# A change to a kernel

A Trainium2 kernel in raw Bass. Each change is traced through the code before it is run; then its result is given, and at the end why.

## The inputs

From the reference program:

~~~python
D_MODEL = 2048
BATCH = 1
SEQ = 512
DEPTH = 1
GRID_W = 64
CTX_LEN = 256
HEAD_DIM = 128
RMS_EPS = 1e-6
N_BRANCH = 4
BRANCH_W = 512
NA_HEADS = 4
NA_WIN_R = 8
NA_WIN_C = 16
NA_QBLOCK = 16
NA_KBLOCK = 32
NA_W = NA_HEADS * HEAD_DIM
SSD_HEADS = 8
SSD_HEAD_DIM = 64
SSD_GROUPS = 2
SSD_STATE = 128
SSD_CONV = 5
SSD_CHUNK = 128
SSD_W = SSD_HEADS * SSD_HEAD_DIM
SSD_XBC_W = SSD_W + 2 * SSD_GROUPS * SSD_STATE
SSD_DT_W = 2 * SSD_HEADS
GQA_HEADS = 4
GQA_KV_HEADS = 2
GQA_W = GQA_HEADS * HEAD_DIM
GQA_KV_W = GQA_KV_HEADS * HEAD_DIM
GQA_QBLOCK = 128
ROPE_THETA = 10000.0
FNET_GROUPS = 4
FNET_GROUP_DIM = 128
FNET_W = FNET_GROUPS * FNET_GROUP_DIM
PROJ_SPLITS = (NA_W, NA_W, NA_W, SSD_W, SSD_XBC_W, SSD_DT_W, GQA_W, GQA_KV_W, GQA_KV_W, FNET_W, N_BRANCH * D_MODEL)
PROJ_W = sum(PROJ_SPLITS)
N_EXPERTS = 16
EXPERT_FF = D_MODEL // 2
CAPACITY_FACTOR = 2
kernel_name = 'hybrid_gated_parallel_mixers_ec_moe_dit'
~~~

The reference program's inputs, by name, type and shape:

~~~text
x: float32 [1, 512, 2048]
c: float32 [1, 2048]
ctx: float32 [1, 256, 2048]
c_ctx: float32 [2048]
w_ada: float32 [1, 2048, 12288]
b_ada: float32 [1, 12288]
norm_mix: float32 [1, 2048]
norm_ffn: float32 [1, 2048]
w_in: float32 [1, 2048, 12816]
na_rpb: float32 [1, 4, 15, 31]
ssd_conv_w: float32 [1, 5, 1024]
ssd_conv_b: float32 [1, 1024]
ssd_a_log: float32 [1, 2, 8]
ssd_dt_bias: float32 [1, 2, 8]
ssd_d: float32 [1, 8]
ssd_norm: float32 [1, 512]
gqa_q_norm: float32 [1, 128]
gqa_k_norm: float32 [1, 128]
w_branch: float32 [1, 4, 512, 2048]
w_out: float32 [1, 2048, 2048]
w_router: float32 [1, 2048, 16]
moe_w_gate: float32 [1, 16, 2048, 1024]
moe_w_up: float32 [1, 16, 2048, 1024]
moe_w_down: float32 [1, 16, 1024, 2048]
final_norm: float32 [2048]
~~~

## The kernel

This version passes the check below. Parts that the changes do not touch are left out, as marked.

~~~python
from contextlib import ExitStack
import numpy as np
import concourse.bass as bass
from concourse import mybir
F32 = mybir.dt.float32
F32R = mybir.dt.float32r
ACT = mybir.ActivationFunctionType
ALU = mybir.AluOpType
AX = mybir.AxisListType
P = 128
D = 2048
N = 512
NCTX = 256
NT = N // P
NTA = (N + NCTX) // P
NA_ALL = N + NCTX
KT = D // P
GRID_W = 64
NA_R, NA_C = 8, 16
HEADS = 4
HD = 128
SH = 8
SHD = 64
BW = 512
NB = 4
# ... lines 26 to 30 left out
SCALE = HD ** -0.5
# ... lines 32 to 35 left out
K_ID, K_ONE, K_TU, K_TL, K_MF, K_MB, K_NAM, K_IOTA, K_SEL, K_EPS, K_W = (
# ... lines 37 to 39 left out
class Steps:
    def __init__(self, engine, sem):
        self.engine, self.sem, self.n = engine, sem, 0
    def done(self, instruction):
        instruction.then_inc(self.sem, 1)
        self.n += 1
    def wait(self):
        self.engine.wait_ge(self.sem, self.n)
def build_layer(nc, a, out):
    with ExitStack() as ctx:
        base = (nc.sbuf_base + 63) // 64 * 64
        def at(name, offset, shape, dtype=F32):
            return nc.alloc_sbuf_tensor_at(name, shape, dtype, offset=base + offset)
        def sem(name):
            return ctx.enter_context(nc.semaphore(name))
        M_RING, M_HT, M_OT, M_YT, M_X, M_K = 0, 65536, 114688, 147456, 180224, 205120
        RING = at("ring", M_RING, [P, SLOTS, KT, SW])
        HT = at("hT", M_HT, [P, KT, N])
        HTC = at("hT_ctx", M_HT + 32768, [P, KT, NCTX])
        OT = at("oT", M_OT, [P, NB, NB, N])
        YT = at("yT", M_YT, [P, KT, N])
        CST = at("cst", M_K, [P, K_W])
# ... lines 62 to 65 left out
        PS = ctx.enter_context(nc.psum_tensor("ps", [P, 8, 512], F32))
        ident = CST[:, K_ID:K_ID + P]
        ones = CST[:, K_ONE:K_ONE + P]
# ... lines 69 to 71 left out
        eps = CST[:, K_EPS:K_EPS + 1]
# ... lines 73 to 80 left out
        MODA = SM0[:, 80:112].rearrange("p (k l) -> p k l", l=2)
        S0 = M_OT + 16384
        XB = at("xb", S0, [P, 2, 776])
        UL = at("u_lat", S0 + 6208, [P, 8, N])
        UC = at("u_ctx", S0 + 22592, [P, 6, NCTX])
        XTOK = at("x_tok", S0 + 28736, [P, NTA, 512])
        BTOK = at("b_tok", S0 + 41024, [P, NTA, 256])
        HF = at("h_f", S0 + 47168, [P, NT, 512])
# ... lines 89 to 95 stand in the diff
        Z = at("z", M_OT, [P, NT, 512])
        SMY = at("small_y", S0 + 6208 - 256, [P, 16])
        dtv, dts, da, ncum, tcum, ecum, etot, wx = (
# ... lines 99 to 125 stand in the diff
        WADA = at("w_ada_sb", M_RING + 49152, [P, KT, P])
        HLO = at("h_lo", M_HT, [P, KT, N], F32R)
        hi_parts = [at("h_hi0", M_HT + 32768, [P, 8, N], F32R), at("h_hi1", M_RING + 57344, [P, 4, N], F32R),
                    at("h_hi2", M_X + 16384, [P, 4, N], F32R)]
        HHI = [hi_parts[0][:, k, :] for k in range(8)] + [hi_parts[1 + k // 4][:, k % 4, :] for k in range(8)]
        WB = at("w_branch_sb", M_X, [P, 2, NB, P])
# ... lines 132 to 174 left out
        groups = []
        for name, c0, mode in chunks:
            load = len(stream)
# ... lines 178 to 186 left out
        for g, gr in enumerate(groups):
            gr["n"] = g
        ada_read, proj_done = sem("ada_read"), sem("proj_done")
        freed = [(ada_read, n + 1) for n in range(ADA1)]
        for load in range(ADA1, len(stream)):
            users = [g["n"] + 1 for g in groups if g["load"] == load or (g["mode"] == "R" and g["load"] == load - 1)]
            freed.append((proj_done, max(users)))
        filled = [sem(f"ring_filled{s}") for s in range(SLOTS)]
        def slot_filled(eng, load):
            eng.wait_ge(filled[load % SLOTS], 16 * (load // SLOTS + 1))
        cst_in, x_in, dtw_zero = sem("cst_in"), [sem("x_in0"), sem("x_in1")], sem("dtw_zero")
        rms_ss, rms_sd, rms_rs, turned, turned_act, turned_dve = (
# ... lines 199 to 205 stand in the diff
            sem("ada_evac"), sem("ada_col"), sem("mod_set"), sem("mod_lat"), sem("mod_ctx"))
        arrive = sem("arrive")
        evac = [sem("evac0"), sem("evac1")]
        conv_tap, conv_done, u_set = sem("conv_tap"), sem("conv_done"), sem("u_set")
        tok_T, tok_x, tok_b = sem("tok_T"), sem("tok_x"), sem("tok_b")
        dt_ps, dt_t, dt_tok, dt_v, dt_act, dt_dve = (
            sem("dt_ps"), sem("dt_t"), sem("dt_tok"), sem("dt_v"), sem("dt_act"), sem("dt_dve"))
        cum_ps, cum_dve, cum_exp, wx_set = sem("cum_ps"), sem("cum_dve"), sem("cum_exp"), sem("wx_set")
        xw_set, st_ps, st_dve = sem("xw_set"), sem("st_ps"), sem("st_dve")
        datri_set, seg_ps, seg_dve, seg_exp, lf_set, m_dve, y_ps, y_dve, y_act, yT_ps, yT_set = (
# ... lines 216 to 221 stand in the diff
        raw_in, ada_in = [sem("raw_in0"), sem("raw_in1")], sem("ada_in")
        gate_ps, gate_set, br_ps, gated, yt_add, ada_tap, ada_ps, stage_set, yt_zero, w_hi, w_lo, hh_hi, hh_lo = (
            sem(n) for n in ("gate_ps", "gate_set", "br_ps", "gated", "yt_add", "ada_tap", "ada_ps",
                             "stage_set", "yt_zero", "w_hi", "w_lo", "hh_hi", "hh_lo"))
        wo_hi, wo_lo, wo_read, y_hi, y_lo = (
            sem("wo_hi"), sem("wo_lo"), sem("wo_read"), sem("y_hi"), sem("y_lo"))
# ... lines 228 to 230 left out
        wr_zero, r_part, r_copy, r_log, r_dve, r_exp, aT_ps, topk, posT_ps, pos_set = (
            sem(n) for n in ("wr_zero", "r_part", "r_copy", "r_log", "r_dve", "r_exp", "aT_ps", "topk", "posT_ps",
                             "pos_set"))
        moe_read, psel_set, pg_set, xs_ps, xs_act, xs_dve, xst_ps, xst_act, xst_dve = (
            sem(n) for n in ("moe_read", "psel_set", "pg_set", "xs_ps", "xs_act", "xs_dve", "xst_ps", "xst_act", "xst_dve"))
        silu_set, hid_set, hidT_ps, hidT_act, hidT_dve, pgt_ps, pgt_set, ye_set, sc_ps, acc_set = (
# ... lines 237 to 242 stand in the diff
        ring6 = [RING[:, s, :, :] for s in range(SLOTS)] + [RING4[:, s, :, :] for s in range(2)]
        RD = 6
        NL = 24
        w_out_v = a["w_out"].rearrange("(k p) n -> p k n", p=P)
        att_scores, att_raw, att_mx, att_exp, att_stat, att_pn, att_pT, att_pT_dve, att_pT_act, att_pv, att_out = (
            sem(n) for n in ("att_scores", "att_raw", "att_mx", "att_exp", "att_stat", "att_pn", "att_pT", "att_pT_dve",
                             "att_pT_act", "att_pv", "att_out"))
        bias_in, bias_set = sem("bias_in"), sem("bias_set")
# ... lines 251 to 255 left out
        gqa = Attention(GQT, GKT, GKV, lambda h: h // 2, ATTG, None, 2, 0)
        na = Attention(NQT, NKT, NV, lambda h: h, ATTN, NBIAS, 0, 1)
        def v_block(at_, kt, h):
            kv = at_.kv_of(h)
            return GKV[:, kt, 256 + kv * HD:256 + (kv + 1) * HD] if at_ is gqa else NV[:, kt, kv * HD:(kv + 1) * HD]
        rounds = {"n": {}}
        def meet(eng, who):
            k = rounds["n"][who] = rounds["n"].get(who, 0) + 1
            eng.drain().then_inc(arrive, 1)
            eng.wait_ge(arrive, 4 * k)
        def token_cols(k, t):
            src, o = (HT, t * P) if t < NT else (HTC, (t - NT) * P)
            return src[:, k:min(k + 4, KT), o:o + P]
        proj_of = lambda *names: [g for g in groups if g["name"] in names]
        block = ctx.enter_context(nc.Block())
        @block.sync
        def _(sp):
            sp.dma_start(CST[:, :], a["cst"]).then_inc(cst_in, 16)
# ... lines 274 to 279 stand in the diff
            sp.wait_ge(proj_done, len(groups))
            sp.sem_inc(w_lo, 2)
            wbr = a["w_branch"].rearrange("i (k p) n -> p i k n", p=P)
            badr = a["b_ada"].rearrange("(a n) -> a n", a=1)
            with sp.Fori(0, NB) as i:
                with sp.Fori(0, 8) as q:
                    for k in range(2):
# ... lines 287 to 289 left out
                        sp.wait_ge(br_ps, n + 1)
                        sp.dma_start(WB[:, k, :, :], wbr[:, bass.ds(i, 1), :, bass.ds((2 * q + k) * P, P)].rearrange(
                            "p i k n -> p (i k) n")).then_inc(wb_in[k], 16)
                        sp.wait_ge(ada_tap, 16 * n + 16)
                        sp.dma_start(WADA[:, :, :], w_ada[:, :, bass.ds(n * P + 2 * D, P)]).then_inc(ada_in, 16)
# ... lines 295 to 301 stand in the diff
                    sp.wait_ge(wo_read, n - 1)
                sp.dma_start(ORAW[:, n % 2, :, :], w_out_v[:, 8 * half:8 * half + 8, c * 512:(c + 1) * 512]).then_inc(raw_in[n % 2], 16)
                if n == 1:
                    sp.dma_start(XN[:, :, :], a["x"].rearrange("(t p) d -> p t d", p=P)).then_inc(rows_in, 16)
# ... lines 306 to 316 left out
            with sp.Fori(0, E // 2) as m:
                for l in range(NL):
                    pos = l % RD
                    dst = ring6[pos].rearrange("p a b -> p (a b)")
                    if l < 16:
                        g = l % 8
                        src = (wg, wu)[l // 8][:, bass.ds(2 * m, 2), 2 * g:2 * g + 2, :]
                        dst = dst.rearrange("p (e k n) -> p e k n", e=2, k=2)
                    else:
                        src = wd[:, bass.ds(2 * m, 2), l - 16, :]
# ... lines 327 to 336 left out
        def _(pe):
# ... lines 338 to 363 left out
            def project(gs):
                for gr in gs:
                    g = gr["n"]
                    slot_filled(pe, gr["load"])
                    if gr["mode"] == "R":
                        slot_filled(pe, gr["load"] + 1)
                    if g >= 2:
                        pe.wait_ge(evac[g % 2], g // 2)
                    s = gr["load"] % SLOTS
                    for k in range(KT):
                        if g == 0:
                            pe.wait_ge(mod_lat, k + 1)
                        if g == 1:
                            pe.wait_ge(mod_ctx, k + 1)
                        if gr["mode"] == "T":
                            w = RING[:, s, k, gr["col"]:gr["col"] + P]
                            x = HTC[:, k, :] if gr["ctx"] else HT[:, k, :]
                            o = PS[:, g % 2, 0:NCTX] if gr["ctx"] else PS[:, g % 2, :]
                            mm = pe.matmul(o, w, x, start=k == 0, stop=k == KT - 1)
                        else:
                            o = PS[:, g % 2, :].rearrange("p (a b) -> p a b", a=2)
                            mm = pe.matmul(o, token_cols(k, gr["t"])[:, 0, :], RING[:, s:s + 2, k, :],
                                           start=k == 0, stop=k == KT - 1)
                    mm.then_inc(proj_done, 1)
# ... lines 388 to 401 left out
            for t in range(NTA):
# ... lines 403 to 405 left out
                src, o = (UL, t * P) if t < NT else (UC, (t - NT) * P)
                for b in range(4):
                    pe.transpose(PS[:, 2 + t % 2, b * P:(b + 1) * P], src[:, b, o:o + P], ident)
# ... lines 409 to 418 stand in the diff
            for n, (i, d, t) in enumerate(steps):
                pe.wait_ge(xw_set, n + 1)
                if i:
                    pe.wait_ge(st_dve, 2 * n - 4 if i > 1 else n - 1)
                for g in range(2):
# ... lines 424 to 462 stand in the diff
                    if n >= 2:
# ... lines 464 to 469 stand in the diff
                    pe.wait_ge(fn_set, g - 1)
                for t in range(NT):
                    for c in range(2):
# ... lines 473 to 482 stand in the diff
                        if n >= 2:
                            pe.wait_ge(att_exp, s.u + n - 1)
                        q = s.q[:, h, t * P:(t + 1) * P]
# ... lines 486 to 512 stand in the diff
                    pe.wait_ge(g_Tset, h)
                for t in range(NT):
# ... lines 515 to 520 stand in the diff
                    mm = pe.transpose(PS[:, 4 + t // 4, (t % 4) * P:(t % 4 + 1) * P], GKV[:, t, g * HD:(g + 1) * HD], ident)
# ... lines 522 to 532 stand in the diff
            pe.wait_ge(hh_lo, KT)
            with pe.Fori(0, NB) as i:
                with pe.Fori(0, 8) as q:
# ... lines 536 to 559 left out
            for n in range(8):
                c, half = divmod(n, 2)
                pe.wait_ge(wo_lo, 2 * n + 2)
                for t in range(NT):
# ... lines 564 to 566 left out
                    for k in range(8):
                        kk = 8 * half + k
                        hi, lo = YHI[:, kk, t * P:(t + 1) * P], YLO[:, kk, t * P:(t + 1) * P]
                        first, last = half == 0 and k == 0, half == 1 and k == 7
# ... lines 571 to 679 left out
        def _(act):
# ... lines 681 to 698 left out
            for k in range(KT):
                act.activation(HTC[:, k, :], HTC[:, k, :], ACT.Identity, bias=MOD[:, 0, k, 1:2],
                               scale=MODA[:, k, 1:2]).then_inc(mod_ctx, 1)
# ... lines 702 to 709 left out
            for n, gr in enumerate(pieces):
# ... lines 711 to 714 left out
                src = PS[:, gr["n"] % 2, 0:w]
# ... lines 716 to 720 left out
            act.copy(DTT[:, 0:N], PS[:, 2, :]).then_inc(dt_t, 1)
            act.copy(DTT[:, N:], PS[:, 3, 0:NCTX]).then_inc(dt_t, 1)
            for gr in proj_of("z"):
                act.wait_ge(proj_done, gr["n"] + 1)
                act.activation(Z[:, gr["t"], :], PS[:, gr["n"] % 2, :], ACT.Silu).then_inc(evac[gr["n"] % 2], 1)
# ... lines 726 to 731 stand in the diff
            act.wait_ge(dt_act, 2)
# ... lines 733 to 754 stand in the diff
                    if gr["n"] % 2 == parity:
# ... lines 756 to 804 stand in the diff
                                else NKT[:, gr["b"], N:] if gr["ctx"] else NKT[:, gr["b"], 0:N])
            evacuate(act, act.copy, proj_of("naq", "nak", "nav"), 0, ndest)
            meet(act, "act")
            attend(na)
            meet(act, "act")
            act.sem_inc(gate_set, 2)
            act.sem_inc(stage_set, 2)
            for k in range(2):
                act.sem_inc(stage_out[k], 16)
            for k in range(KT):
                act.copy(HHI[k], HT[:, k, :]).then_inc(hh_hi, 1)
# ... lines 816 to 876 left out
        def _(dve):
# ... lines 878 to 903 left out
            for n, gr in enumerate(pieces):
# ... lines 905 to 908 left out
                for tap in range(5):
                    wcol = COL[:, Q_CW + 5 * b + tap:Q_CW + 5 * b + tap + 1]
                    src = XB[:, n % 2, o + tap:o + tap + w]
# ... lines 912 to 950 left out
            st = Steps(dve, st_dve)
            v3 = lambda ap: ap.rearrange("p (h c) -> p h c", c=SHD)
# ... lines 953 to 964 left out
            assert st.n == 18
            sg, mm_, yy = Steps(dve, seg_dve), Steps(dve, m_dve), Steps(dve, y_dve)
            for t in range(NT):
                dve.wait_ge(seg_ps, t + 1)
                if t:
# ... lines 970 to 976 stand in the diff
                mm_.done(tt(LSEG[:, 8:16, :], LSEG[:, 8:16, :], bj(dts, 1).to_broadcast([P, SH, P]), ALU.mult))
                mm_.wait()
                dve.wait_ge(lf_set, t + 1)
                mm_.done(tt(LSEG[:, 0:8, :], LSEG[:, 0:8, :], LSEG[:, 8:16, :], ALU.add))
                mm_.wait()
                mm_.done(tt(LSEG[:, 0:8, :].rearrange("p (g e) l -> p g e l", g=2),
                            LSEG[:, 0:8, :].rearrange("p (g e) l -> p g e l", g=2),
                            PS[:, 7, 0:256].rearrange("p (g l) -> p g l", g=2).unsqueeze(2).to_broadcast([P, 2, 4, P]), ALU.mult))
                dve.wait_ge(y_ps, t + 1)
# ... lines 986 to 997 stand in the diff
                yy.wait()
                yy.done(tt(T0, T0, Z[:, t, :], ALU.mult))
                dve.wait_ge(y_act, 3 * t + 3)
                yy.done(dve.reciprocal(m0[:, t, 2:4], m0[:, t, 0:2]))
                yy.wait()
# ... lines 1003 to 1008 left out
                dve.tensor_copy(OT[:, 1, :, t * P:(t + 1) * P], PS[:, 7, :].rearrange("p (a b) -> p a b", a=4)).then_inc(yT_set, 1)
            meet(dve, "dve")
            def evacuate(gs, parity, dest):
                for gr in gs:
                    if gr["n"] % 2 == parity:
# ... lines 1014 to 1031 stand in the diff
            v.wait()
            dve.tensor_reduce(SMG[:, 0:16], q16(SQ[:, :, :]), AX.X, ALU.add).then_inc(g_ms, 1)
            dve.wait_ge(g_sqk, 1)
            dve.tensor_reduce(SMG[:, 16:28], q16(SQK[:, :, :]), AX.X, ALU.add).then_inc(g_ms, 1)
            dve.wait_ge(g_sd, 1)
            dve.reciprocal(SMG[:, 32:60], SMG[:, 32:60]).then_inc(g_rs, 1)
            dve.wait_ge(g_rs, 1)
            v.done(tt(q16(GQR[:, :, :]), q16(GQR[:, :, :]), SMG[:, 32:48].unsqueeze(2).to_broadcast([P, 16, HD]), ALU.mult))
# ... lines 1040 to 1046 stand in the diff
                dve.tensor_copy(GQT[:, h, :], PS[:, 2, :]).then_inc(g_Tset, 1)
# ... lines 1048 to 1085 stand in the diff
                            dve.wait_ge(att_pv, s.h + h)
                        dve.tensor_copy(s.pt[:, 0:4, t * P:(t + 1) * P],
                                        PS[:, 4, :].rearrange("p (a b) -> p a b", a=4)).then_inc(att_pT_dve, 1)
            attend(gqa)
            meet(dve, "dve")
            ndest = lambda gr: (NV[:, gr["t"], :] if gr["mode"] == "R" else NQT[:, gr["b"], :] if gr["name"] == "naq"
                                else NKT[:, gr["b"], N:] if gr["ctx"] else NKT[:, gr["b"], 0:N])
            evacuate(proj_of("naq", "nak", "nav"), 1, ndest)
            meet(dve, "dve")
            attend(na)
            meet(dve, "dve")
            dve.sem_inc(ada_tap, 16)
            dve.sem_inc(gated, 2)
            for k in range(KT):
                dve.wait_ge(hh_hi, k + 1)
                tt(HLO[:, k, :], HT[:, k, :], HHI[k].bitcast(F32), ALU.subtract).then_inc(hh_lo, 1)
# ... lines 1102 to 1245 left out
        def _(pool):
            tt = pool.tensor_tensor
            pool.memset(CSILP[:, :, :], 0.0).then_inc(pads_zero, 1)
            for t in range(NTA):
                if t >= 2:
                    pool.wait_ge(turned, t - 1)
                src = a["x"][t * P:(t + 1) * P, :] if t < NT else a["ctx"][(t - NT) * P:(t - NT + 1) * P, :]
# ... lines 1253 to 1259 left out
            v3 = lambda ap: ap.rearrange("p (h c) -> p h c", c=SHD)
# ... lines 1261 to 1268 left out
            for t in range(NT):
                if t:
                    pool.wait_ge(seg_ps, t)
                for d, tri in enumerate((triu, tril)):
                    tt(DATRI[:, 8 * d:8 * d + 8, :], tri.unsqueeze(1).to_broadcast([P, SH, P]),
                       da[:, t, 8 * d:8 * d + 8].unsqueeze(2).to_broadcast([P, SH, P]), ALU.mult).then_inc(datri_set, 1)
                pool.wait_ge(seg_exp, 2 * t + 1)
                tt(LSEG[:, 0:8, :], LSEG[:, 0:8, :], dts[:, t, 0:8].unsqueeze(2).to_broadcast([P, SH, P]),
# ... lines 1277 to 1288 stand in the diff
            pool.wait_ge(g_rs, 1)
            k3 = kraw.rearrange("p t (h c) -> p t h c", c=HD)
            rk = SMG[:, 48:60].rearrange("p (t h) -> p t h", h=2).unsqueeze(3).to_broadcast([P, NTA, 2, HD])
            v.done(tt(k3, k3, rk, ALU.mult))
            v.wait()
            for h in range(2):
# ... lines 1295 to 1311 stand in the diff
                for k in range(2):
                    n = 2 * q + k
                    pool.wait_ge(raw_in[k], 16 * q + 16)
                    pool.wait_ge(br_ps, n + 1)
                    tt(WHI[:, k, :, :], RAW[:, k, :, :], ones.unsqueeze(1).to_broadcast([P, KT, P]),
# ... lines 1317 to 1347 left out
def constants():
# ... lines 1349 to 1364 left out
    dft_c = np.concatenate([np.cos(k), np.sin(k)], 1).astype(np.float32)
    k = (np.outer(np.arange(N), np.arange(N)) % N) * (2 * np.pi / N)
    cs = np.stack([np.cos(k), -np.sin(k)], 1) / np.sqrt(N * P)
    dft_n = cs.reshape(NT, P, 2 * N).transpose(1, 0, 2).reshape(P, -1).astype(np.float32)
# ... lines 1369 to 1372 left out
    rope = np.stack([np.cos(ang), np.sin(ang)], 1).astype(np.float32)
    rope = rope.reshape(NT, P, 128).transpose(1, 0, 2).reshape(P, -1)
# ... lines 1375 to 1387 left out
    rpb_win = np.stack([rpb[:, :, 63 - c:127 - c] for c in range(GRID_W)])
# ... lines 1389 to 1403 left out
~~~

## The check

Each version is built for the chip and then run in the instruction-level simulator with its race detector on. The run must end, and the outputs must be finite and agree with the reference within bounds. A version can fail by a data race, a semaphore race, a deadlock, NaN or inf, wrong values, a read of memory that it has not written, or a refusal by the build. The simulator fills memory that was never written with NaN and refuses most reads of bytes that still belong to an earlier tile.

## Change 1, to the kernel above

~~~diff
--- before.py
+++ after.py
@@ -89,7 +89,8 @@
         HB = at("h_b", S0 + 55360, [P, NT, 512])
         SM = at("small_ssd", S0, [P, 12, NTA * 16])
         LSEG = at("l_seg", S0 + 63552, [P, 16, P])
-        assert S0 + 63552 + 8192 <= M_X + 25024
+        SPILL = at("spill_stage", S0 + 71744, [P, 512])
+        assert S0 + 71744 + 2048 <= M_X + 24928
         DTT = at("dt_t", S0 + 63552, [P, NA_ALL])
         DATRI = at("da_tri", S0 + 6208, [P, 16, P])
         TMP = at("tmp_ssd", S0 + 22592, [P, 3, 512])
@@ -99,27 +100,26 @@
             SM[:, i, :].rearrange("p (t j) -> p t j", j=16) for i in range(8))
         ex, m0, lnu, ded = (SM[:, i, :].rearrange("p (t j) -> p t j", j=16) for i in range(8, 12))
         aneg = SMY
-        FT = at("f_t", M_YT, [P, 4, N])
-        XCS = at("xcs", M_YT + 8192, [P, NT, 4, 256])
-        DFTN = at("dft_n", M_YT + 24576, [P, NT, 2, N])
-        DFTC = at("dft_c", M_YT + 40960, [P, 256])
+        FT = at("f_t", M_OT + 24576, [P, 4, N])
+        XCS = at("xcs", M_YT + 12288, [P, NT, 4, 256])
+        DFTN = at("dft_n", M_YT + 28672, [P, NT, 2, N])
+        DFTC = at("dft_c", M_YT + 45056, [P, 256])
         GQR = at("gq_raw", M_OT, [P, NT, 512])
         GKV = at("gkv_raw", M_YT, [P, NTA, 512])
         GQT = at("gq_t", M_YT + 12288, [P, HEADS, N])
         GKT = at("gk_t", M_YT + 20480, [P, 2, NA_ALL])
-        SQ = at("gsq", M_YT + 26624, [P, NT, 512])
-        SQK = at("gsqk", M_YT + 34816, [P, NTA, 256])
-        ROPE = at("rope", M_YT + 40960, [P, NT, 2, 64])
-        RTQ = at("rot_q", M_YT + 43008, [P, 4, 256])
-        RTK = at("rot_k", M_YT + 47104, [P, 4, 128])
-        SMG = at("small_g", M_YT + 49152, [P, 64])
-        ATTG = (at("pg", M_YT + 26624, [P, 2, NA_ALL]), at("ptg", M_YT + 32768, [P, NTA, N]), at("sg", M_YT + 49408, [P, 4, 16]))
+        SQ = at("gsq", M_OT + 16384, [P, NT, 512])
+        SQK = at("gsqk", M_YT + 46080, [P, NTA, 256])
+        RTQ = at("rot_q", M_YT + 46080, [P, 4, 256])
+        RTK = at("rot_k", M_YT + 50176, [P, 4, 128])
+        ROPE = at("rope", M_YT + 52224, [P, NT, 2, 64])
+        SMG = at("small_g", M_YT + 54272, [P, 64])
+        ATTG = (at("pg", M_YT + 26624, [P, 3, NA_ALL]), at("ptg", M_YT + 35840, [P, NTA, N]), at("sg", M_YT + 49408, [P, 4, 16]))
         NQT = at("nq_t", M_YT, [P, HEADS, N])
         NKT = at("nk_t", M_YT + 8192, [P, HEADS, NA_ALL])
         NV = at("n_v", M_YT + 20480, [P, NTA, 512])
-        ATTN = (at("pn", M_YT + 32768, [P, 2, NA_ALL]), at("ptn", M_YT + 38912, [P, NTA, N]), at("sn", M_YT + 55040, [P, 4, 16]))
-        NBIAS = at("n_bias", M_YT + 51200, [P, 15, GRID_W])
-        assert 55040 + 256 <= M_K - M_YT
+        ATTN = (at("pn", M_YT + 32768, [P, 3, NA_ALL]), at("ptn", M_HT + 32768, [P, NTA, N]), at("sn", M_YT + 49664, [P, 4, 16]))
+        NBIAS = at("n_bias", M_YT + 41984, [P, 2, 15, GRID_W])
         RAW = at("w_raw", M_RING, [P, 2, KT, P])
         WLO = at("w_lo", M_RING + 16384, [P, 2, KT, P], F32R)
         WHI = at("w_hi", M_RING + 32768, [P, 2, KT, P], F32R)
@@ -199,7 +199,7 @@
             sem(n) for n in ("rms_ss", "rms_sd", "rms_rs", "turned", "turned_act", "turned_dve"))
         NORM3, NORM5 = NTA, NTA + NT
         small_in = sem("small_in")
-        SMALL_DTW, SMALL_DFT, SMALL_ROPE, SMALL_WR, SMALL_G2 = 16, 48, 64, 80, 96
+        SMALL_DTW, SMALL_TABLES, SMALL_WR, SMALL_G2 = 16, 48, 64, 80
         pads_zero, csil_set, csilp_set = sem("pads_zero"), sem("csil_set"), sem("csilp_set")
         xn_set = sem("xn_set")
         ada_evac, ada_col, mod_set, mod_lat, mod_ctx = (
@@ -216,6 +216,8 @@
             sem(n) for n in ("datri_set", "seg_ps", "seg_dve", "seg_exp", "lf_set", "m_dve", "y_ps", "y_dve",
                              "y_act", "yT_ps", "yT_set"))
         fc_ps, fc_set, fn_ps, fn_set = (sem(n) for n in ("fc_ps", "fc_set", "fn_ps", "fn_set"))
+        spill_out, f_in, gq_in, gkv_in = (sem(n) for n in ("spill_out", "f_in", "gq_in", "gkv_in"))
+        dftn_in = sem("dftn_in")
         g_dve, g_pool, g_sqk, g_ms, g_sd, g_rs, g_T, g_Tset = (
             sem(n) for n in ("g_dve", "g_pool", "g_sqk", "g_ms", "g_sd", "g_rs", "g_T", "g_Tset"))
         wb_in, brow_in, stage_out = [sem("wb_in0"), sem("wb_in1")], [sem("brow0"), sem("brow1")], [sem("st0"), sem("st1")]
@@ -237,6 +239,8 @@
             sem(n) for n in ("silu_set", "hid_set", "hidT_ps", "hidT_act", "hidT_dve", "pgt_ps", "pgt_set", "ye_set",
                              "sc_ps", "acc_set"))
         o_set, o_out = sem("o_set"), sem("o_out")
+        spilled = [g for g in groups if g["name"] in ("f", "gq", "gkv")]
+        spill_dram = nc.dram_tensor("spill", [len(spilled), P, 512], F32).ap()
         ada_dram = nc.dram_tensor("ada_rest", [4 * D], F32).ap()
         before4 = [len([n for n in range(len(stream)) if n % SLOTS == s]) for s in range(SLOTS)] + [0, 0]
         filled += [sem("ring_filled4"), sem("ring_filled5")]
@@ -274,6 +278,13 @@
             sp.dma_start(COL[:, :], a["colp"]).then_inc(cst_in, 16)
             sp.dma_start(ROW[:, :], a["rowp"].partition_broadcast(P)).then_inc(cst_in, 16)
             for load, src in enumerate(stream):
+                if load == proj_of("nav")[0]["load"]:
+                    sp.wait_ge(spill_out, 16 * len(spilled))
+                    sp.wait_ge(arrive, 4)
+                    back = lambda n0, n1: spill_dram[n0:n1].rearrange("g p n -> p g n")
+                    sp.dma_start(FT[:, :, :], back(0, 4)).then_inc(f_in, 16)
+                    sp.dma_start(GQR[:, :, :], back(4, 8)).then_inc(gq_in, 16)
+                    sp.dma_start(GKV[:, :, :], back(8, 14)).then_inc(gkv_in, 16)
                 if load >= SLOTS:
                     sp.wait_ge(*freed[load - SLOTS])
                 sp.dma_start(RING[:, load % SLOTS, :, :], src).then_inc(filled[load % SLOTS], 16)
@@ -295,7 +306,7 @@
                         sp.wait_ge(ada_ps, n + 1)
                         sp.dma_start(BROW[0:1, k, :], badr[:, bass.ds(n * P + 2 * D, P)]).then_inc(brow_in[k], 16)
             sp.wait_ge(ada_tap, 16 + 16 * 64)
-            sp.wait_ge(arrive, 4 * 7)
+            sp.wait_ge(arrive, 4 * 6)
             for n in range(8):
                 c, half = divmod(n, 2)
                 if n >= 2:
@@ -409,10 +420,12 @@
                 for b in range(2):
                     mm = pe.transpose(PS[:, 6 + t % 2, b * P:(b + 1) * P], src[:, 4 + b, o:o + P], ident)
                 mm.then_inc(tok_T, 1)
+            project(spilled[0:1])
             pe.wait_ge(dt_dve, 7)
             pe.matmul(PS[:, 5, 0:48], triu, da[:, :, 0:8], start=True, stop=True)
             pe.matmul(PS[:, 5, 48:96], tril, da[:, :, 8:16], start=True, stop=True)
             pe.matmul(PS[:, 5, 96:192], ones, da[:, :, :], start=True, stop=True).then_inc(cum_ps, 1)
+            project(spilled[1:2])
             steps = [(i, d, t) for i, ft in enumerate(zip((4, 5, 0, 1, 2), (5, 4, 3, 2, 1))) for d, t in enumerate(ft)]
             pe.wait_ge(tok_x, NTA)
             pe.wait_ge(tok_b, NTA)
@@ -424,39 +437,40 @@
                     mm = pe.matmul(PS[:, 2 + d, g * 256:(g + 1) * 256], BTOK[:, t, g * P:(g + 1) * P],
                                    TMP[:, d, g * 256:(g + 1) * 256], start=True, stop=True)
                 mm.then_inc(st_ps, 1)
+                if n % 2 and n < 8:
+                    project(spilled[2 + n // 2:3 + n // 2])
             for t in range(NT):
                 pe.wait_ge(datri_set, 2 * t + 2)
                 if t:
-                    pe.wait_ge(seg_dve, 16 * t)
+                    pe.wait_ge(y_dve, 11 * t)
                     pe.wait_ge(yT_set, t)
                 else:
                     pe.wait_ge(st_dve, 18)
                 for j in range(4):
-                    pe.matmul(PS[:, j, :], ones, DATRI[:, 4 * j:4 * j + 4, :], start=True, stop=True)
+                    pe.matmul(PS[:, 2 + j, :], ones, DATRI[:, 4 * j:4 * j + 4, :], start=True, stop=True)
                 for g in range(2):
                     mm = pe.matmul(PS[:, 7, g * P:(g + 1) * P], UL[:, 4 + g, t * P:(t + 1) * P],
                                    UL[:, 6 + g, t * P:(t + 1) * P], start=True, stop=True)
                 mm.then_inc(seg_ps, 1)
-                if t:
-                    pe.wait_ge(y_dve, 11 * (t - 1) + 4)
+                project(spilled[6 + 2 * t:7 + 2 * t])
+                pe.wait_ge(seg_dve, 16 * t + 8)
                 for d, h in enumerate((HF, HB)):
                     for g in range(2):
-                        pe.matmul(PS[:, 5 + d, g * 256:(g + 1) * 256], UL[:, 6 + g, t * P:(t + 1) * P],
+                        pe.matmul(PS[:, 2 + d, g * 256:(g + 1) * 256], UL[:, 6 + g, t * P:(t + 1) * P],
                                   h[:, t, g * 256:(g + 1) * 256], start=True, stop=True)
                 pe.wait_ge(m_dve, 3 * t + 3)
                 for h in range(SH):
-                    mm = pe.matmul(PS[:, 4, h * SHD:(h + 1) * SHD], LSEG[:, h, :], XTOK[:, t, h * SHD:(h + 1) * SHD],
+                    mm = pe.matmul(PS[:, 6, h * SHD:(h + 1) * SHD], LSEG[:, h, :], XTOK[:, t, h * SHD:(h + 1) * SHD],
                                    start=True, stop=True)
                 mm.then_inc(y_ps, 1)
+                project(spilled[7 + 2 * t:8 + 2 * t])
                 pe.wait_ge(y_dve, 11 * t + 11)
                 for b in range(4):
                     mm = pe.transpose(PS[:, 7, b * P:(b + 1) * P], TMP[:, 0, b * P:(b + 1) * P], ident)
                 mm.then_inc(yT_ps, 1)
             meet(pe, "pe")
-            project(proj_of("f"))
-            pe.wait_ge(small_in, SMALL_DFT)
-            pe.wait_ge(evac[0], (proj_of("f")[-1]["n"] + 2) // 2)
-            pe.wait_ge(evac[1], (proj_of("f")[-1]["n"] + 1) // 2)
+            pe.wait_ge(f_in, 16)
+            pe.wait_ge(small_in, SMALL_TABLES)
             for g in range(4):
                 for t in range(NT):
                     n = g * NT + t
@@ -464,6 +478,7 @@
                         pe.wait_ge(fc_set, n - 1)
                     pe.matmul(PS[:, 2 + n % 2, 0:256], FT[:, g, t * P:(t + 1) * P], DFTC[:, :],
                               start=True, stop=True).then_inc(fc_ps, 1)
+            pe.wait_ge(dftn_in, 16)
             for g in range(4):
                 pe.wait_ge(fc_set, NT * (g + 1))
                 if g >= 2:
@@ -473,10 +488,17 @@
                         mm = pe.matmul(PS[:, 4 + g % 2, :], XCS[:, t, g, c * P:(c + 1) * P], DFTN[:, t, c, :],
                                        start=t + c == 0, stop=t + c == NT)
                 mm.then_inc(fn_ps, 1)
-            meet(pe, "pe")
-            def attend(s, bank0):
+            def attend(s):
                 units = [(h, t) for h in range(HEADS) for t in range(NT)]
-                for n in range(len(units) + 1):
+                def values(h):
+                    pe.wait_ge(att_pT_dve, s.u + NT * (h + 1))
+                    pe.wait_ge(att_pT_act, s.u + NT * (h + 1))
+                    if h:
+                        pe.wait_ge(att_out, s.h + h)
+                    for k in range(NTA):
+                        mm = pe.matmul(PS[:, 6, :], v_block(s, k, h), s.pt[:, k, :], start=k == 0, stop=k == NTA - 1)
+                    mm.then_inc(att_pv, 1)
+                for n in range(len(units) + 2):
                     if n < len(units):
                         h, t = units[n]
                         b = 2 * (n % 2)
@@ -486,27 +508,20 @@
                         pe.matmul(PS[:, b, :], q, s.k[:, s.kv_of(h), 0:N], start=True, stop=True)
                         pe.matmul(PS[:, b + 1, 0:NCTX], q, s.k[:, s.kv_of(h), N:], start=True,
                                   stop=True).then_inc(att_scores, 1)
-                    if n:
-                        m = n - 1
+                    if n >= 2:
+                        m = n - 2
                         h, t = units[m]
+                        if t == 0 and h:
+                            values(h - 1)
                         pe.wait_ge(att_pn, s.u + m + 1)
                         if m:
                             pe.wait_ge(att_pT_dve, s.u + m)
                             pe.wait_ge(att_pT_act, s.u + m)
                         for k in range(NTA):
                             mm = pe.transpose(PS[:, 4 + k // 4, (k % 4) * P:(k % 4 + 1) * P],
-                                              s.p[:, m % 2, k * P:(k + 1) * P], ident)
+                                              s.p[:, m % 3, k * P:(k + 1) * P], ident)
                         mm.then_inc(att_pT, 1)
-                        if t == NT - 1:
-                            pe.wait_ge(att_pT_dve, s.u + m + 1)
-                            pe.wait_ge(att_pT_act, s.u + m + 1)
-                            if h >= 1:
-                                pe.wait_ge(att_out, s.h + h)
-                            for k in range(NTA):
-                                mm = pe.matmul(PS[:, 6, :], v_block(s, k, h), s.pt[:, k, :], start=k == 0,
-                                               stop=k == NTA - 1)
-                            mm.then_inc(att_pv, 1)
-            project(proj_of("gq", "gkv"))
+                values(HEADS - 1)
             pe.wait_ge(g_dve, 3 + 6 * NT)
             for h in range(HEADS):
                 if h:
@@ -515,6 +530,7 @@
                     mm = pe.transpose(PS[:, 2, t * P:(t + 1) * P], GQR[:, t, h * HD:(h + 1) * HD], ident)
                 mm.then_inc(g_T, 1)
             pe.wait_ge(g_pool, 3 + 6 * NT)
+            pe.wait_ge(fn_set, 4)
             for g in range(2):
                 pe.wait_ge(g_Tset, HEADS + g)
                 for t in range(NTA):
@@ -522,11 +538,11 @@
                 mm.then_inc(g_T, 1)
             pe.wait_ge(g_Tset, HEADS + 2)
             meet(pe, "pe")
-            attend(gqa, 0)
+            attend(gqa)
             meet(pe, "pe")
             project(proj_of("naq", "nak", "nav"))
             meet(pe, "pe")
-            attend(na, 0)
+            attend(na)
             meet(pe, "pe")
             pe.sem_inc(ada_ps, 2)
             pe.sem_inc(br_ps, 2)
@@ -726,6 +742,14 @@
             for t in range(NTA):
                 act.wait_ge(tok_T, t + 1)
                 act.copy(BTOK[:, t, :], PS[:, 6 + t % 2, 0:256]).then_inc(tok_b, 1)
+            def spill(n):
+                gr = spilled[n]
+                act.wait_ge(proj_done, gr["n"] + 1)
+                if n:
+                    act.wait_ge(spill_out, 16 * n)
+                act.copy(SPILL[:, :], PS[:, gr["n"] % 2, :]).then_inc(evac[gr["n"] % 2], 1)
+                act.wait_ge(evac[gr["n"] % 2], gr["n"] // 2 + 1)
+                act.dma_start(spill_dram[n], SPILL[:, :]).then_inc(spill_out, 16)
             act.activation(aneg[:, :], ROW[:, R_ALOG:R_ALOG + 16], ACT.Exp).then_inc(dt_act, 1)
             act.wait_ge(dt_v, 1)
             act.activation(m0, dtv, ACT.Abs).then_inc(dt_act, 1)
@@ -733,22 +757,27 @@
             act.activation(ex, m0, ACT.Exp, scale=-1.0).then_inc(dt_act, 1)
             act.wait_ge(dt_act, 3)
             act.activation(lnu, ex, ACT.Ln, bias=CST[:, K_ONE:K_ONE + 1]).then_inc(dt_act, 1)
+            spill(0)
             act.wait_ge(cum_dve, 1)
             act.activation(ecum, ncum, ACT.Exp, scale=-1.0).then_inc(cum_exp, 1)
             act.wait_ge(cum_dve, 2)
             act.activation(etot, PS[:, 5, 96:192].rearrange("p (t j) -> p t j", j=16), ACT.Exp).then_inc(cum_exp, 1)
             act.activation(tcum, tcum, ACT.Exp).then_inc(cum_exp, 1)
+            for n in range(1, 6):
+                spill(n)
             for t in range(NT):
                 act.wait_ge(seg_dve, 16 * t + 8)
                 act.activation(LSEG[:, 0:8, :], LSEG[:, 0:8, :], ACT.Exp).then_inc(seg_exp, 1)
                 act.wait_ge(seg_dve, 16 * t + 16)
                 act.activation(LSEG[:, 8:16, :], LSEG[:, 8:16, :], ACT.Exp).then_inc(seg_exp, 1)
+                spill(6 + 2 * t)
                 act.wait_ge(y_dve, 11 * t + 7)
                 for g in range(2):
                     act.activation(TMP[:, 2, g * 256:(g + 1) * 256], TMP[:, 0, g * 256:(g + 1) * 256], ACT.Square,
                                    accum_out=ex[:, t, g:g + 1]).then_inc(y_act, 1)
                 act.wait_ge(y_act, 3 * t + 2)
                 act.activation(m0[:, t, 0:2], ex[:, t, 0:2], ACT.Sqrt, bias=eps, scale=1.0 / 256).then_inc(y_act, 1)
+                spill(7 + 2 * t)
             meet(act, "act")
             def evacuate(eng, copy, gs, parity, dest):
                 for gr in gs:
@@ -756,49 +785,45 @@
                         eng.wait_ge(proj_done, gr["n"] + 1)
                         w = NCTX if gr.get("ctx") else 512
                         copy(dest(gr), PS[:, parity, 0:w]).then_inc(evac[parity], 1)
-            evacuate(act, act.copy, proj_of("f"), 0, lambda gr: FT[:, gr["b"], :])
             for n in range(1, 16, 2):
                 act.wait_ge(fc_ps, n + 1)
                 act.wait_ge(fc_set, n)
                 act.copy(XCS[:, n % NT, n // NT, :], PS[:, 2 + n % 2, 0:256]).then_inc(fc_set, 1)
+            act.wait_ge(g_ms, 2)
+            act.activation(SMG[:, 32:60], SMG[:, 0:28], ACT.Sqrt, bias=eps, scale=1.0 / HD).then_inc(g_sd, 1)
             for g in range(4):
                 act.wait_ge(fn_ps, g + 1)
                 act.copy(OT[:, 3, g, :], PS[:, 4 + g % 2, :]).then_inc(fn_set, 1)
-            meet(act, "act")
-            gdest = lambda gr: GQR[:, gr["t"], :] if gr["name"] == "gq" else GKV[:, gr["t"], :]
-            evacuate(act, act.copy, proj_of("gq", "gkv"), 0, gdest)
-            act.wait_ge(g_ms, 2)
-            act.activation(SMG[:, 32:60], SMG[:, 0:28], ACT.Sqrt, bias=eps, scale=1.0 / HD).then_inc(g_sd, 1)
             for g in range(2):
                 act.wait_ge(g_T, HEADS + g + 1)
                 act.copy(GKT[:, g, :], PS[:, 4:6, :].rearrange("p a b -> p (a b)")[:, 0:NA_ALL]).then_inc(g_Tset, 1)
             meet(act, "act")
             def attend(s):
-                for n in range(HEADS * NT + 1):
+                def head_out(h):
+                    act.wait_ge(att_pv, s.h + h + 1)
+                    act.copy(OT[:, s.o, h, :], PS[:, 6, :]).then_inc(att_out, 1)
+                for n in range(HEADS * NT + 2):
                     if n < HEADS * NT:
-                        h, t = divmod(n, NT)
                         act.wait_ge(att_mx, s.u + n + 1)
-                        pr = s.p[:, n % 2, :]
+                        pr = s.p[:, n % 3, :]
                         if s.bias is None:
-                            if n >= 2:
-                                act.wait_ge(att_pT, s.u + n - 1)
+                            if n >= 3:
+                                act.wait_ge(att_pT, s.u + n - 2)
                             src = PS[:, 2 * (n % 2):2 * (n % 2) + 2, :].rearrange("p a b -> p (a b)")[:, 0:NA_ALL]
                             sc = SCALE
                         else:
                             src, sc = pr, 1.0
                         act.activation(pr, src, ACT.Exp, bias=s.st[:, 1, n:n + 1], scale=sc,
                                        accum_out=s.st[:, 2, n:n + 1]).then_inc(att_exp, 1)
-                    if n:
-                        m = n - 1
+                    if n >= 2:
+                        m = n - 2
                         h, t = divmod(m, NT)
+                        if t == 0 and h:
+                            head_out(h - 1)
                         act.wait_ge(att_pT, s.u + m + 1)
-                        if t == 0 and h:
-                            act.wait_ge(att_pv, s.h + h)
                         act.copy(s.pt[:, 4:6, t * P:(t + 1) * P],
                                  PS[:, 5, 0:256].rearrange("p (a b) -> p a b", a=2)).then_inc(att_pT_act, 1)
-                        if t == NT - 1:
-                            act.wait_ge(att_pv, s.h + h + 1)
-                            act.copy(OT[:, s.o, h, :], PS[:, 6, :]).then_inc(att_out, 1)
+                head_out(HEADS - 1)
             attend(gqa)
             meet(act, "act")
             ndest = lambda gr: (NV[:, gr["t"], :] if gr["mode"] == "R" else NQT[:, gr["b"], :] if gr["name"] == "naq"
@@ -970,7 +995,7 @@
                     dve.wait_ge(y_ps, t)
                 for j in range(16):
                     mask = CST[:, K_MF:K_MF + P] if j < 8 else CST[:, K_MB:K_MB + P]
-                    sg.done(stt(LSEG[:, j, :], PS[:, j // 4, (j % 4) * P:(j % 4 + 1) * P], ncum[:, t, j:j + 1], mask,
+                    sg.done(stt(LSEG[:, j, :], PS[:, 2 + j // 4, (j % 4) * P:(j % 4 + 1) * P], ncum[:, t, j:j + 1], mask,
                                 ALU.add, ALU.add))
                 dve.wait_ge(seg_exp, 2 * t + 2)
                 bj = lambda x, d: x[:, t, 8 * d:8 * d + 8].unsqueeze(2)
@@ -986,12 +1011,12 @@
                 if t:
                     dve.wait_ge(yT_ps, t)
                 T0, T1 = TMP[:, 0, :], TMP[:, 1, :]
-                yy.done(tt(v3(T0), v3(PS[:, 5, :]), bj(ecum, 0).to_broadcast([P, SH, SHD]), ALU.mult))
-                yy.done(tt(v3(T1), v3(PS[:, 6, :]), bj(ecum, 1).to_broadcast([P, SH, SHD]), ALU.mult))
+                yy.done(tt(v3(T0), v3(PS[:, 2, :]), bj(ecum, 0).to_broadcast([P, SH, SHD]), ALU.mult))
+                yy.done(tt(v3(T1), v3(PS[:, 3, :]), bj(ecum, 1).to_broadcast([P, SH, SHD]), ALU.mult))
                 yy.wait()
                 yy.done(tt(T0, T0, T1, ALU.add))
                 yy.wait()
-                yy.done(tt(T0, T0, PS[:, 4, :], ALU.add))
+                yy.done(tt(T0, T0, PS[:, 6, :], ALU.add))
                 yy.done(tt(v3(T1), v3(XTOK[:, t, :]), ROW[:, R_DSK:R_DSK + SH].unsqueeze(2).to_broadcast([P, SH, SHD]), ALU.mult))
                 yy.wait()
                 yy.done(tt(T0, T0, T1, ALU.add))
@@ -1014,18 +1039,12 @@
                         dve.wait_ge(proj_done, gr["n"] + 1)
                         w = NCTX if gr.get("ctx") else 512
                         dve.tensor_copy(dest(gr), PS[:, parity, 0:w]).then_inc(evac[parity], 1)
-            evacuate(proj_of("f"), 1, lambda gr: FT[:, gr["b"], :])
             for n in range(0, 16, 2):
                 dve.wait_ge(fc_ps, n + 1)
                 if n:
                     dve.wait_ge(fc_set, n)
                 dve.tensor_copy(XCS[:, n % NT, n // NT, :], PS[:, 2, 0:256]).then_inc(fc_set, 1)
-            meet(dve, "dve")
-            gdest = lambda gr: GQR[:, gr["t"], :] if gr["name"] == "gq" else GKV[:, gr["t"], :]
-            evacuate(proj_of("gq", "gkv"), 1, gdest)
-            last = proj_of("gkv")[-1]["n"]
-            for par in range(2):
-                dve.wait_ge(evac[par], (last + 2 - par) // 2)
+            dve.wait_ge(gq_in, 16)
             v = Steps(dve, g_dve)
             q16 = lambda ap: ap.rearrange("p t (h c) -> p (t h) c", c=HD)
             v.done(tt(SQ[:, :, :], GQR[:, :, :], GQR[:, :, :], ALU.mult))
@@ -1040,7 +1059,7 @@
             v.wait()
             v.done(tt(q16(GQR[:, :, :]), q16(GQR[:, :, :]), ROW[:, R_QG:R_QG + HD].unsqueeze(1).to_broadcast([P, 16, HD]), ALU.mult))
             v.wait()
-            dve.wait_ge(small_in, SMALL_ROPE)
+            dve.wait_ge(small_in, SMALL_TABLES)
             rotate(v, tt, GQR, RTQ, ROPE, HEADS)
             for h in range(HEADS):
                 dve.wait_ge(g_T, h + 1)
@@ -1048,38 +1067,40 @@
             meet(dve, "dve")
             def attend(s):
                 units = HEADS * NT
-                for n in range(units + 1):
+                stat = Steps(dve, att_stat)
+                stat.n = 2 * s.u
+                for n in range(units + 2):
                     if n < units:
                         h, t = divmod(n, NT)
                         dve.wait_ge(att_scores, s.u + n + 1)
                         src = PS[:, 2 * (n % 2):2 * (n % 2) + 2, :].rearrange("p a b -> p (a b)")
                         if s.bias is not None:
-                            if n >= 2:
-                                dve.wait_ge(att_pT, s.u + n - 1)
+                            if n >= 3:
+                                dve.wait_ge(att_pT, s.u + n - 2)
                             if t == 0:
-                                dve.wait_ge(bias_in, 32 * (h + 1))
-                                tt(NBIAS[:, :, :], NBIAS[:, :, :],
-                                   CST[:, K_NAM:K_NAM + GRID_W].unsqueeze(1).to_broadcast([P, 15, GRID_W]), ALU.add).then_inc(bias_set, 1)
                                 dve.wait_ge(bias_set, h + 1)
-                            pr = s.p[:, n % 2, :]
+                            pr = s.p[:, n % 3, :]
                             u0 = 7 - 2 * t
-                            stt(pr[:, 0:N], src[:, 0:N], SCALE, NBIAS[:, u0:u0 + 8, :].rearrange("p a b -> p (a b)"),
+                            stt(pr[:, 0:N], src[:, 0:N], SCALE, NBIAS[:, h % 2, u0:u0 + 8, :].rearrange("p a b -> p (a b)"),
                                 ALU.mult, ALU.add)
                             ts(pr[:, N:], src[:, N:NA_ALL], SCALE, None, ALU.mult).then_inc(att_raw, 1)
                             dve.wait_ge(att_raw, n + 1)
                             src, sc = pr, 1.0
                         else:
                             src, sc = src[:, 0:NA_ALL], SCALE
-                        st0, st1, st3 = s.st[:, 0, n:n + 1], s.st[:, 1, n:n + 1], s.st[:, 3, n:n + 1]
-                        dve.tensor_reduce(st0, src, AX.X, ALU.max).then_inc(att_stat, 1)
-                        dve.wait_ge(att_stat, 2 * s.u + 2 * n + 1)
+                        st0, st1 = s.st[:, 0, n:n + 1], s.st[:, 1, n:n + 1]
+                        stat.done(dve.tensor_reduce(st0, src, AX.X, ALU.max))
+                        stat.wait()
                         ts(st1, st0, -sc, None, ALU.mult).then_inc(att_mx, 1)
-                        dve.wait_ge(att_exp, s.u + n + 1)
-                        dve.reciprocal(st3, s.st[:, 2, n:n + 1]).then_inc(att_stat, 1)
-                        dve.wait_ge(att_stat, 2 * s.u + 2 * n + 2)
-                        ts(s.p[:, n % 2, :], s.p[:, n % 2, :], st3, None, ALU.mult).then_inc(att_pn, 1)
-                    if n:
+                    if 1 <= n <= units:
                         m = n - 1
+                        dve.wait_ge(att_exp, s.u + m + 1)
+                        st3 = s.st[:, 3, m:m + 1]
+                        stat.done(dve.reciprocal(st3, s.st[:, 2, m:m + 1]))
+                        stat.wait()
+                        ts(s.p[:, m % 3, :], s.p[:, m % 3, :], st3, None, ALU.mult).then_inc(att_pn, 1)
+                    if n >= 2:
+                        m = n - 2
                         h, t = divmod(m, NT)
                         dve.wait_ge(att_pT, s.u + m + 1)
                         if t == 0 and h:
@@ -1277,12 +1298,10 @@
                    ALU.mult).then_inc(lf_set, 1)
             meet(pool, "pool")
             pool.dma_start(DFTC[:, :], a["dft_c"]).then_inc(small_in, 16)
-            pool.dma_start(DFTN[:, :, :, :], a["dft_n"].rearrange("p (t c n) -> p t c n", t=NT, c=2)).then_inc(small_in, 16)
-            meet(pool, "pool")
             pool.dma_start(ROPE[:, :, :, :], a["rope"].rearrange("p (t c n) -> p t c n", t=NT, c=2)).then_inc(small_in, 16)
-            last = proj_of("gkv")[-1]["n"]
-            for par in range(2):
-                pool.wait_ge(evac[par], (last + 2 - par) // 2)
+            pool.wait_ge(f_in, 16)
+            pool.dma_start(DFTN[:, :, :, :], a["dft_n"].rearrange("p (t c n) -> p t c n", t=NT, c=2)).then_inc(dftn_in, 16)
+            pool.wait_ge(gkv_in, 16)
             v = Steps(pool, g_pool)
             kraw = GKV[:, :, 0:256]
             tt(SQK[:, :, :], kraw, kraw, ALU.mult).then_inc(g_sqk, 1)
@@ -1295,17 +1314,26 @@
                 kh = GKV[:, :, h * HD:(h + 1) * HD]
                 v.done(tt(kh, kh, ROW[:, R_KG:R_KG + HD].unsqueeze(1).to_broadcast([P, NTA, HD]), ALU.mult))
             v.wait()
-            pool.wait_ge(small_in, SMALL_ROPE)
+            pool.wait_ge(small_in, SMALL_TABLES)
             rotate(v, tt, GKV, RTK, ROPE, 2)
             meet(pool, "pool")
             meet(pool, "pool")
-            meet(pool, "pool")
+            def load_bias(h):
+                for rr in range(2):
+                    pool.dma_start(NBIAS[rr * GRID_W:(rr + 1) * GRID_W, h % 2, :, :],
+                                   a["rpb_win"][:, h, 1 - rr:16 - rr, :]).then_inc(bias_in, 16)
+            load_bias(0)
+            load_bias(1)
+            pool.wait_ge(bias_in, 64)
             for h in range(HEADS):
-                if h:
-                    pool.wait_ge(att_raw, 4 * h)
-                for rr in range(2):
-                    pool.dma_start(NBIAS[rr * GRID_W:(rr + 1) * GRID_W, :, :],
-                                   a["rpb_win"][:, h, 1 - rr:16 - rr, :]).then_inc(bias_in, 16)
+                if h >= 2:
+                    pool.wait_ge(att_raw, NT * (h - 1))
+                    load_bias(h)
+                    pool.wait_ge(bias_in, 32 * (h + 1))
+                tt(NBIAS[:, h % 2, :, :], NBIAS[:, h % 2, :, :],
+                   CST[:, K_NAM:K_NAM + GRID_W].unsqueeze(1).to_broadcast([P, 15, GRID_W]), ALU.add).then_inc(bias_set, 1)
+                if h == 1:
+                    meet(pool, "pool")
             meet(pool, "pool")
             pool.memset(YT[:, :, :], 0.0).then_inc(yt_zero, 1)
             with pool.Fori(0, 32) as q:
~~~

### Trace

1. Inventory, in diff order.
 - Layout: new `SPILL`; `FT`, `XCS`, `DFTN`, `DFTC`, `SQ`, `SQK`, `RTQ`, `RTK`, `ROPE`, `SMG` move; `pg`/`pn` get three slots, `ptn` goes to `M_HT + 32768`, `NBIAS` gets two slots.
 - Semaphores: `SMALL_TABLES`; `spill_out`, `f_in`, `gq_in`, `gkv_in`, `dftn_in`. DRAM `spill`, 14 blocks.
 - SP: reload before the first `nav` load; `arrive` 4*7 becomes 4*6.
 - PE: 14 projections (banks 0, 1) inside the SSD phase, seg banks 0-3 become 2-5, y bank 4 becomes 6, state outputs 5/6 become 2/3; f-phase meet removed; `attend` deepened by one unit.
 - ACT: `spill(n)`, reordered copies, new `attend`. DVE: bank numbers, `gq_in`, new `attend`. Pool: table loads, `load_bias` with two slots.

2. `SPILL`. S0 = 114688+16384 = 131072. LSEG ends at S0+71744 = 202816; SPILL takes 202816..204864. M_K = 205120, so 256 bytes remain; the assert (204864 <= 205152) holds. Other M_X tenants that are printed (`WB`, `h_hi2`) are used after the mixers. Lines 62-65 are left out.

3. f/g layout, relative to M_YT: GKV 0..12288, XCS 12288..28672, DFTN 28672..45056, DFTC ..46080, SQK 46080..52224, ROPE 52224..54272, SMG ..54528. RTQ 46080..50176 and RTK 50176..52224 lie on SQK. GQT 12288..20480 and GKT 20480..26624 lie on XCS. FT lies exactly on `OT[:, 3]`, GQR on `OT[:, 0]`, SQ on `OT[:, 2]`.

4. Can those overlays race with the meet gone? GQT is written after `g_T`, raised by PE after all fn matmuls; the Trainium skill (TensorE) states that matmuls start and complete in program order, so XCS has been read. GKT waits on `g_T` 5 and 6 likewise. `OT[:, 3, g]` is written by ACT, which already passed `fc_ps` 16, so FT is fully read. RTQ follows DVE's own reduction of SQK through `g_ms`, `g_sd`, `g_rs`; RTK follows Pool's `g_rs` wait. Each overlay has its edge.

5. Reload. SP waits `spill_out` 16*14 = 224 and `arrive` 4. Is `arrive` 4 the post-SSD meet? Printed meets: PE 5, ACT 5, DVE 5, Pool 5 (after SSD, two after `rotate`, one at h == 1, one at the end). SP's old 4*7 stood against six printed rounds, now 4*6 against five; that wait follows the whole branch loop, which gets past its first `br_ps` wait only after the na meet, so the unseen round lies after the branches. Round 1 is therefore post-SSD, and UL, Z, LSEG are dead when FT, GQR, GKV land.

6. Can SP stall PE? At SW = 256, SLOTS = 4, naq and nak take loads L-4..L-1, nav starts at L. Those four slots wait for gq and gkv users, all projected by the end of SSD. PE needs naq only after gqa. No cycle.

7. Spill indices. PE: 0, 1, then n = 1,3,5,7 give 2..5, then t = 0..3 give 6..13. ACT: 0, 1..5, 6+2t, 7+2t. Counts match. `project` needs evac of group g-2: spilled[6] needs spill(4), before ACT's t loop; spilled[8] needs spill(6); spilled[13] needs spill(11), end of ACT's t = 2. ACT's spill(6) sits after both exponentials of t = 0, and PE issues that projection just after `seg_ps`; spill(7)'s projection precedes PE's `y_dve` 11 wait. No ring of waits.
 `evac` wait n//2+1 is the exact parity count; SPILL reuse waits `spill_out` 16*n, one DMA in flight at a time.

8. SSD banks. t = 0 writes 2-5 after `st_dve` 18. Bank 5 held the cum sums, read by ACT for `etot`: PE passed `xw_set`, whose data descends from `tcum`'s exponential, issued after `etot`; the intervening lines are left out. Bank 6 was last read for BTOK, `tok_b` waited. In t, state outputs enter 2 and 3 after `seg_dve` 16t+8, when j = 0..7 are read; DVE's j = 8..15 then read only 4 and 5. Next t waits `y_dve` 11t, after reads of 2, 3, 6, and `yT_set` t for bank 7. Projection banks 0 and 1 are touched by ACT alone. The removed `y_dve` 11(t-1)+4 is covered by 11t.

9. f/g start. `small_in`: 16 + dft_c + rope = 48 = `SMALL_TABLES`; it is the sum of all in flight, so no partial count passes. `SMALL_WR` 64 and `SMALL_G2` 80 drop by one DMA. `dftn_in` is waited before fn. ACT's `g_ms` wait before the fn copies depends on DVE and Pool only, through `gq_in`/`gkv_in`, so PE's `fn_set` stall ends. K transposes into banks 4, 5 gained `fn_set` 4.

10. Attention layout. gqa: pg 26624..35840, ptg ..48128, sg 49408..49664. na: NV ends 32768, pn ..41984, NBIAS ..49664, sn 49664..49920. ptn (12288 bytes) over HTC (16384) begins after the meet that ends nav projection; HHI[0] after the final one.

11. `attend` by hand. n = 0, 1: scores only on PE; n = 2: scores 2 wait `att_exp` 1, transposes of unit 0 wait `att_pn` 1, set by DVE at its n = 1. n = 3: exp 3 reuses slot 0 after `att_pT` 1 (na: DVE waits the same before raw). n = 6: `values(0)` waits evacuations 4 on both engines, done at their n = 5; then unit 4's `pt` write waits `att_pv` 1 on DVE, and ACT's `head_out(0)` waits it too. n = 17 handles unit 15; `values(3)` and `head_out(3)` close. `values(h)` waits `att_out` h before bank 6. `att_stat` starts at 2*s.u and gains 32 per run.

12. Bias. Pool loads slots 0, 1 after meet 3 (gqa's ptg dead), waits 64, adds both, meets. h = 2 waits `att_raw` 4, loads slot 0, waits 96; h = 3 waits 8, 128. DVE waits `bias_set` h+1. The add is SBUF only, legal on Pool. Slot 0's earlier add is ordered through `bias_set` to `att_raw`.

13. DRAM order: f 0..3, gq 4..7, gkv 8..13 match FT, GQR, GKV shapes, given that groups follow b and t order; the group-building lines are left out.

14. Weighing: no fault found. The riskiest new access is ACT's `OT[:, 3, g]` write over FT, closed by `act.wait_ge(fc_ps, n + 1)` at n = 15. Residual doubt is unseen tenants near SPILL and unseen uses of banks 0 and 1 in SSD. The forecast is a pass.

Verdict before the run: it passes the check (chance of passing: 86 in 100).

### Result

The version passed the check.

## Why change 1 passed

A near version failed with a semaphore race:

~~~text
SemaphoreRace: PE (I-1784) waits for semaphore $116 small_in >= 48, which can be met by Pool (I-6838) (incremented it to 32), Pool (I-6839) (incremented it to 48) and also by Pool (I-6839) (incremented it to 48), Pool (I-6840) (incremented it to 64): on hardware the wait may pass after either.
~~~

From that version to this one (the hunks that bear on the fault; 6 others are left out):

~~~diff
--- before.py
+++ after.py
@@ -200,5 +200,5 @@
         NORM3, NORM5 = NTA, NTA + NT
         small_in = sem("small_in")
-        SMALL_DTW, SMALL_DFT, SMALL_ROPE, SMALL_WR, SMALL_G2 = 16, 48, 64, 80, 96
+        SMALL_DTW, SMALL_TABLES, SMALL_WR, SMALL_G2 = 16, 48, 64, 80
         pads_zero, csil_set, csilp_set = sem("pads_zero"), sem("csil_set"), sem("csilp_set")
         xn_set = sem("xn_set")
@@ -218,4 +218,5 @@
         fc_ps, fc_set, fn_ps, fn_set = (sem(n) for n in ("fc_ps", "fc_set", "fn_ps", "fn_set"))
         spill_out, f_in, gq_in, gkv_in = (sem(n) for n in ("spill_out", "f_in", "gq_in", "gkv_in"))
+        dftn_in = sem("dftn_in")
         g_dve, g_pool, g_sqk, g_ms, g_sd, g_rs, g_T, g_Tset = (
             sem(n) for n in ("g_dve", "g_pool", "g_sqk", "g_ms", "g_sd", "g_rs", "g_T", "g_Tset"))
@@ -474,5 +471,5 @@
             meet(pe, "pe")
             pe.wait_ge(f_in, 16)
-            pe.wait_ge(small_in, SMALL_DFT)
+            pe.wait_ge(small_in, SMALL_TABLES)
             for g in range(4):
                 for t in range(NT):
@@ -482,4 +479,5 @@
                     pe.matmul(PS[:, 2 + n % 2, 0:256], FT[:, g, t * P:(t + 1) * P], DFTC[:, :],
                               start=True, stop=True).then_inc(fc_ps, 1)
+            pe.wait_ge(dftn_in, 16)
             for g in range(4):
                 pe.wait_ge(fc_set, NT * (g + 1))
@@ -1066,5 +1060,5 @@
             v.done(tt(q16(GQR[:, :, :]), q16(GQR[:, :, :]), ROW[:, R_QG:R_QG + HD].unsqueeze(1).to_broadcast([P, 16, HD]), ALU.mult))
             v.wait()
-            dve.wait_ge(small_in, SMALL_ROPE)
+            dve.wait_ge(small_in, SMALL_TABLES)
             rotate(v, tt, GQR, RTQ, ROPE, HEADS)
             for h in range(HEADS):
@@ -1307,6 +1299,7 @@
             meet(pool, "pool")
             pool.dma_start(DFTC[:, :], a["dft_c"]).then_inc(small_in, 16)
-            pool.dma_start(DFTN[:, :, :, :], a["dft_n"].rearrange("p (t c n) -> p t c n", t=NT, c=2)).then_inc(small_in, 16)
             pool.dma_start(ROPE[:, :, :, :], a["rope"].rearrange("p (t c n) -> p t c n", t=NT, c=2)).then_inc(small_in, 16)
+            pool.wait_ge(f_in, 16)
+            pool.dma_start(DFTN[:, :, :, :], a["dft_n"].rearrange("p (t c n) -> p t c n", t=NT, c=2)).then_inc(dftn_in, 16)
             pool.wait_ge(gkv_in, 16)
             v = Steps(pool, g_pool)
@@ -1322,5 +1315,5 @@
                 v.done(tt(kh, kh, ROW[:, R_KG:R_KG + HD].unsqueeze(1).to_broadcast([P, NTA, HD]), ALU.mult))
             v.wait()
-            pool.wait_ge(small_in, SMALL_ROPE)
+            pool.wait_ge(small_in, SMALL_TABLES)
             rotate(v, tt, GKV, RTK, ROPE, 2)
             meet(pool, "pool")
~~~

The place where the near version broke was `small_in`. Once the meet after the f phase is gone, Pool issues its table loads back to back. The rule comes from the message and the DMA skill page: where several DMAs in flight share a semaphore, a wait short of their total may be filled by the wrong ones.

The near version put dft_c, dft_n and rope on `small_in`, from 16 to 32, 48 and 64, while PE waited for `SMALL_DFT` = 48. The message shows that wait met by I-6838 and I-6839, or by I-6839 and I-6840 (likely dft_c, dft_n and rope in that order). PE could then start without dft_c landed.

Here only `pool.dma_start(DFTC[:, :], a["dft_c"])` and the rope load follow the 16, and `SMALL_TABLES` = 48 needs both in full. dft_n counts on `dftn_in`, which PE awaits with `pe.wait_ge(dftn_in, 16)` before the fn matmuls.

In the original kernel, Pool issued rope after the removed `meet(pool, "pool")`, which PE joined only after its wait for 48. That ordered them. The lines that next raise `small_in`, to 64, are not printed. What the near version's race would do on a chip is not run.

The trace in hindsight. The forecast was right. Step 9 decided it: dft_c and rope take `small_in` from 16 to 48, the whole total in flight, and dft_n has its own semaphore. Step 14 named the FT overlay as the riskiest access, whereas the near version broke at the table loads of step 9. Steps that rested on left-out lines: 2 (tenants near `SPILL`), 5 (the unseen meet round, the seventh before the change and the sixth after it), 6 (stream order), 8 (the `tcum` chain) and 13 (group order); step 9 did not trace when the DMA that takes `small_in` to 64 is issued. The pass settles in the simulator the doubts about tenants near `SPILL` and uses of banks 0 and 1.

To carry over. When a change removes a meet between DMAs that share a semaphore, add up every increment now in flight at each wait; a wait below that total needs its own semaphore or a different grouping of the loads, unless each increment that it does not count is ordered after the wait or after the increments that it counts.
